# A change to a kernel

A Trainium2 kernel in raw Bass. Each change is traced through the code before it is run; then its result is given, and at the end why.

## The inputs

From the reference program:

~~~python
D_MODEL = 1024
BATCH = 1
SEQ = 256
DEPTH = 1
ATTN_HEADS = 8
HEAD_DIM = D_MODEL // 16
ATTN_WIDTH = ATTN_HEADS * HEAD_DIM
ROPE_DIM = HEAD_DIM // 4
ROPE_THETA = 500000.0
MOBA_BLOCK = 256
MOBA_TOP_K = 3
QUERY_CHUNK = 64
POOL_WINDOWS = (2, 4, 8, 16)
POOL_GROUPS = len(POOL_WINDOWS)
POOL_WIDTH = D_MODEL // 2
POOL_GROUP_DIM = POOL_WIDTH // POOL_GROUPS
N_BRANCHES = 2
IN_WIDTH = 3 * ATTN_WIDTH + POOL_WIDTH + N_BRANCHES * D_MODEL
D_FF = 2816
CONV_WIDTH = 3
EPS = 1e-6
NEG_INF = -1e30
MIX_WIDTH = D_MODEL
CONV_CH = MIX_WIDTH // 2
RWKV_CH = MIX_WIDTH - CONV_CH
RWKV_HEAD = 64
RWKV_HEADS = RWKV_CH // RWKV_HEAD
CONV_WIDTH_2 = 31
LORA_W = 64
LORA_A = 64
LORA_G = 128
RWKV_PROJ = 3 * RWKV_CH + LORA_W + LORA_A + LORA_G
IN_PROJ = 2 * CONV_CH + RWKV_PROJ
RWKV_SPLITS = [RWKV_CH, 2 * RWKV_CH, 3 * RWKV_CH, 3 * RWKV_CH + LORA_W, 3 * RWKV_CH + LORA_W + LORA_A]
PEER_HEADS = 8
PEER_NKEYS = 128
PEER_EXPERTS = PEER_NKEYS * PEER_NKEYS
PEER_DQ = 256
def setup_inputs(seed=0):
    out = dict(first_inputs(seed))
    for name, value in second_inputs(seed + 1).items():
        if name != "x":
            out[name + "_2"] = value
    return out
def setup_inputs(seed=0):
    import zlib
    import numpy as np
    out = dict(_drawn_inputs(seed))
    spreads = {}
    factors = {'norm_mix_g': 4.576,
     'b_gate': 2.944,
     'q_norm_g': 8.0,
     'k_norm_g': 8.0,
     'norm_ffn_g': 3.805,
     'conv_b': 3.99,
     'ada_b_2': 3.942,
     'norm_mix_g_2': 7.234,
     'conv_dw_b_2': 64.0,
     'conv_ln_w_2': 64.0,
     'conv_ln_b_2': 64.0,
     'rwkv_w2_2': 35.688,
     'rwkv_a0_2': 5.326,
     'rwkv_k_k_2': 41.128,
     'rwkv_k_a_2': 5.36,
     'rwkv_gn_w_2': 64.0,
     'rwkv_gn_b_2': 64.0,
     'norm_ffn_g_2': 64.0,
     'final_g_2': 8.066,
     'conv_dw_w_2': 4.813,
     'rwkv_w0_2': 7.643,
     'peer_w_q_2': 8.0,
     'peer_sub_keys_2': 8.0,
     'peer_u_2': 8.0,
     'peer_v_2': 8.0}
    for name, (base, spread) in spreads.items():
        noise = np.random.default_rng([zlib.crc32(name.encode()), seed]).standard_normal(out[name].shape)
        drawn = base * np.exp(spread * noise) if base else spread * noise
        out[name] = __import__('jax').numpy.asarray(drawn.astype(out[name].dtype))
    for name, factor in factors.items():
        out[name] = (out[name] * factor).astype(out[name].dtype)
    return out
~~~

## The kernel

This version passes the check below. Parts that the changes do not touch are left out, as marked.

~~~python
from contextlib import ExitStack
import concourse.bass as bass
from concourse import mybir
F32 = mybir.dt.float32
F32R = mybir.dt.float32r
U32 = mybir.dt.uint32
ACT = mybir.ActivationFunctionType
ALU = mybir.AluOpType
AX = mybir.AxisListType.X
P = 128
TOK = 256
D = 1024
# ... lines 13 to 32 left out
assert W_OUT2 % RING == 0
# ... lines 34 to 36 left out
assert ADA == ADA_EARLY + 32
# ... lines 38 to 41 left out
VECTORS = [
# ... lines 43 to 47 left out
    ("norm_ffn_g_2", 8), ("final_g_2", 8), ("eps", 3),
# ... lines 49 to 55 left out
CONSTS = [
    ("ident", 128), ("ones", 128), ("iota", 128),
    ("head", 128), ("m16u", 128), ("m16l", 128), ("mel", 128), ("msu", 128), ("miu", 128),
    ("eye64", 64), ("reset", 256),
# ... lines 60 to 69 left out
GRAM = [
    (("B", "Z"), [("DU", "m16u")]),
    (("Z", "B"), [("DL", "m16l"), ("EL", "mel")]),
]
NEUMANN = [
    [("DL", "DU", "D2U", "act"), ("DU", "DL", "D2L", "act")],
    [("D2L", "R", "R", "add"), ("D2L", "D2U", "DU", "act")],
    [("D2U", "D2L", "DL", "act"), ("K", "Z", "AK", "msu")],
    [("DL", "R", "R", "add"), ("DU", "DL", "D2L", "act")],
    [("D2L", "R", "R", "add"), ("B", "R", "RB", "miu")],
    [("R", "turn", "D2U", "act"), ("R", "EL", "DU", "copy")],
    [("EL", "R", "DL", "act"), ("EL", "R", "R", "eye")],
    [("DL", "DU", "EL", "act"), ("K", "R", "RK", "miu")],
# ... lines 83 to 99 left out
ACT_TAPS = 20
class Chain:
    def __init__(self, eng, sem):
        self.eng, self.sem, self.n, self.i, self.per, self.n0 = eng, sem, 0, None, 0, 0
    def mark(self, ins):
        ins.then_inc(self.sem, 1)
        self.n += 1
    def wait(self):
        self.eng.wait_ge(self.sem, self.n if self.i is None else self.i * self.per + self.n)
    def after(self, ins):
        self.mark(ins)
        self.wait()
    def enter(self, i, per):
        self.i, self.per, self.n0 = i, per, self.n
    def leave(self, count):
        assert self.n - self.n0 == self.per, (self.n - self.n0, self.per)
        self.n = self.n0 + self.per * count
        self.i = None
def build(nc, ins, out):
    with ExitStack() as ctx:
# ... lines 120 to 126 left out
        bank = [ctx.enter_context(nc.psum_tensor(f"bank{b}", [P, 512], F32)) for b in range(8)]
# ... lines 128 to 145 left out
        def V(name, n=1, at=0):
            return vec[:, COL[name] + at:COL[name] + at + n]
        ident = kept[:, 0:128]
        ones = kept[:, 128:256]
        iota = kept[:, 256:384]
        def C(name, n=None):
            a = CAT[name] - KEPT
            return arena[:, a:a + (n or dict(CONSTS)[name])]
        class Arena:
            def __init__(self, at, end=32768):
                self.at, self.end = at, end
            def __call__(self, n):
                a = self.at
                self.at += n
                assert self.at <= self.end, (self.at, self.end)
# ... lines 161 to 192 left out
        assert A.at <= ada_at
# ... lines 194 to 207 left out
        B = Arena(PAST)
# ... lines 209 to 223 left out
        cy = tiles(B(4 * 286), 4, 286)
        co = tiles(B(4 * TOK), 4)
# ... lines 226 to 231 left out
        rstd2 = B(TOK)
# ... lines 233 to 236 left out
        AK, RB, RK, EL, R_, DU, DL = (unit() for _ in range(7))
        D2U, D2L = (arena[:, PAST + n:PAST + n + 1024].rearrange("p (b h s) -> p b h s", b=4, h=4) for n in (1024, 3072))
        HALF = [slice(0, 64), slice(64, 128)]
        def neu_bank(s, b, k):
            return bank[2 * ((4 * s + b) % 3) + k][:, 0:256]
        def own_taps(f):
            return bank[6 + f // 2][:, (f % 2) * TOK:(f % 2) * TOK + TOK]
        MAT = dict(EL=EL, R=R_, DU=DU, DL=DL, D2U=D2U, D2L=D2L, AK=AK, RB=RB, RK=RK)
        W = Arena(PAST + 3 * 2048, PAST + 4 * 2048)
        m1 = tiles(W(1024), 2, 512)
        m2 = tiles(W(1024), 2, 512)
        W = Arena(PAST + 5 * 2048, PAST + 9 * 2048)
# ... lines 249 to 252 left out
        st = W(1024).rearrange("p (c f j) -> p c f j", c=4, f=4)
        sa = tiles(W(1024), 2, 512)
        yy = tiles(W(1024), 4)
# ... lines 256 to 303 left out
        S = sem
# ... lines 305 to 309 left out
        def _(sp):
# ... lines 311 to 318 left out
            def load_all(b, src, n0, count):
                assert count % RING == 0
# ... lines 321 to 373 left out
        def _(act):
# ... lines 375 to 383 left out
            def splits(b, count):
                assert count % RING == 0
# ... lines 386 to 390 left out
            def load_sqrt():
                act.activation(warm[:, :], V("eps"), ACT.Sqrt)
            def norm(n, shift=None):
                act.wait_ge(S("norm_ssq"), n + 1)
                act.activation(rstd_[:, :], bank[7][:, 0:TOK], ACT.Sqrt, bias=V("eps"), scale=1.0 / D)\
                   .then_inc(S("norm_std"), 1)
                for k in range(KT):
# ... lines 398 to 400 left out
                    else:
                        act.activation(x_hi[:, k], y_[:, k], ACT.Identity, bias=shift[:, k:k + 1])\
# ... lines 403 to 416 left out
            act.activation(csil[:, :], V("c_2", 8), ACT.Silu).then_inc(S("c_wide"), 1)
            act.wait_ge(S("c_wide"), 1)
            for k in range(KT):
                act.activation(c_wide[:, k], ones[:, 0:32], ACT.Copy, scale=csil[:, k:k + 1]).then_inc(S("c_wide"), 1)
# ... lines 421 to 423 left out
            def exps(h):
# ... lines 425 to 428 left out
                act.activation(pex[:, b, 0:128], sm[:, b, 0:128], ACT.Exp, bias=stats[:, 4 * b:4 * b + 1],
                               accum_out=stats[:, 4 * b + 2:4 * b + 3]).then_inc(S("p_exp"), 1)
                act.activation(pex[:, b, 128:384], sm[:, b, 128:384], ACT.Exp, bias=stats[:, 4 * b + 1:4 * b + 2],
# ... lines 432 to 438 left out
            def pool_taken(half):
                act.wait_ge(S("pool_mixed"), half + 1)
                for g in (2 * half, 2 * half + 1):
                    act.activation(pool_out[:, g], bank[6][:, (g % 2) * TOK:(g % 2) * TOK + TOK], ACT.Copy,
                                   scale=V("pool_scale", 1, g)).then_inc(S("pool_out"), 1)
            for j in range(32):
# ... lines 445 to 453 left out
                else:
                    m = act.activation(gates[:, j - 16], src, ACT.Identity, bias=V("b_gate", 1, j - 16))
# ... lines 456 to 459 left out
                if j == 8:
                    act.wait_ge(S("qk_ssq"), 1)
                    act.activation(qk_rstd, bank[2][:, 0:32], ACT.Sqrt, bias=V("eps"), scale=1.0 / 64).then_inc(S("qk_std"), 1)
# ... lines 463 to 506 left out
            def ffn_step(q, i=0):
                b = FFN + 3 * q - 1 if q else FFN
                for h in range(2):
# ... lines 510 to 515 left out
                    act.activation(cv[:, h], bank[h][:, 0:TOK], ACT.Identity, scale=column("conv_w", (2 * q + h) * 3 + 2, 24, i),
                                   bias=column("conv_b", 2 * q + h, 8, i)).then_inc(S("up_taken"), 1)
# ... lines 518 to 542 left out
            def kept_part(n):
                m = n if n < 10 else n - 8
                mix_taken(n, xs[:, m], scale=keep_mu[:, m:m + 1])
# ... lines 546 to 555 left out
            for f in range(4):
                half = slice((f % 2) * TOK, (f % 2) * TOK + TOK)
                act.activation(sw[:, f], bank[2 + f // 2][:, half], ACT.Sigmoid, bias=V("rwkv_w0_2", 1, f)).then_inc(S("decay"), 1)
            for f in range(4):
                half = slice((f % 2) * TOK, (f % 2) * TOK + TOK)
                act.activation(aa[:, f], bank[4 + f // 2][:, half], ACT.Sigmoid, bias=V("rwkv_a0_2", 1, f)).then_inc(S("rate"), 1)
# ... lines 562 to 570 left out
            act.activation(kk_rstd, bank[2][:, 0:16], ACT.Sqrt).then_inc(S("kk_norm"), 1)
            gate_part(11)
            act.wait_ge(S("cum"), 4)
            act.activation(e1[:, :, :], cum[:, :, :], ACT.Exp, scale=-LAMBDA)
            gate_part(12)
            act.activation(e2[:, :, :], cum[:, :, :], ACT.Exp, scale=LAMBDA).then_inc(S("e2"), 1)
            gate_part(13)
            act.wait_ge(S("cum"), 5)
            act.activation(sw[:, :, :], sw[:, :, :], ACT.Exp, scale=-LAMBDA).then_inc(S("e3"), 1)
# ... lines 580 to 587 left out
            def tap_pair(m):
                tap, g = 1 + m // 2, m % 2
                if m >= 3:
                    act.wait_ge(S("tap_added"), m - 2)
                for f in (2 * g, 2 * g + 1):
                    ins_ = act.activation(tap_product[:, 2 * (m % 3) + f % 2], cy[:, f, tap:tap + 256], ACT.Copy,
                                          scale=V("conv_dw_w_2", 1, 31 * f + tap))
                ins_.then_inc(S("tap_made"), 1)
            act.wait_ge(S("conv_in"), 4)
            pair = 0
            for n in range(18, 22):
                kept_part(n)
                tap_pair(pair)
                pair += 1
                for t in range(2):
                    token_major(2 * (n - 18) + t)
            while pair < 8:
                tap_pair(pair)
                pair += 1
            for s, step in enumerate(NEUMANN):
                for b in range(4):
                    for k, (lhs, rhs, dst, how) in enumerate(step):
                        if how != "act":
                            continue
# ... lines 612 to 638 stand in the diff
                               ACT.Copy).then_inc(S("y_out"), 1)
            for f in range(4):
                act.wait_ge(S("ln_y"), f + 1)
                act.activation(co[:, f], co[:, f], ACT.Silu, scale=V("conv_ln_w_2", 1, f), bias=V("conv_ln_b_2", 1, f))\
                   .then_inc(S("conv_silu"), 1)
            act.wait_ge(S("y_centred"), 2)
            act.activation(ysq[:, :, :], yy[:, :, :], ACT.Square).then_inc(S("y_sq"), 1)
            for f in range(4):
                act.wait_ge(S("conv_silu"), f + 1)
                act.activation(x_hi[:, f], co[:, f], ACT.Copy).then_inc(S("mixed_hi"), 1)
            act.wait_ge(S("y_var"), 1)
            act.activation(y_rstd, bank[4][:, 0:16], ACT.Sqrt, bias=V("eps", 1, 1), scale=1.0 / 64).then_inc(S("y_std"), 1)
            for f in range(4):
                act.wait_ge(S("y_done"), f // 2 + 1)
                act.activation(x_hi[:, 4 + f], yf[:, f], ACT.Copy).then_inc(S("mixed_hi"), 1)
            load_sqrt()
            for k in range(KT):
                split(W_OUT2 + k + AHEAD)
# ... lines 657 to 685 left out
            def gates_in(g):
                act.wait_ge(S("hots"), g + 1)
                for k in range(4):
                    m = act.activation(hot[:, g % 2, 0, k], hot[:, g % 2, 0, k], ACT.Copy, scale=gT[:, 4 * g + k:4 * g + k + 1])
# ... lines 690 to 738 left out
            act.activation(arena[:, 4096:4096 + TOK], bank[4][:, 0:TOK], ACT.Sqrt, bias=V("eps"), scale=1.0 / D)\
               .then_inc(S("norm_std"), 1)
        @block.vector
        def _(dve):
# ... lines 743 to 751 left out
            def splits(b, count):
                assert count % RING == 0
# ... lines 754 to 756 left out
            def sum_squares(n, s_):
                dve.wait_ge(S("norm_sq"), KT * (n + 1))
                for w in (4, 2, 1):
                    own.after(dve.tensor_tensor(s_[:, 0:w], s_[:, 0:w], s_[:, w:2 * w], ALU.add))
                dve.sem_inc(S("norm_sum"), 1)
            def norm(n, g, shift=None):
                dve.wait_ge(S("norm_std"), n + 1)
                own.after(dve.reciprocal(rstd_, rstd_))
# ... lines 765 to 782 left out
            norm(0, V("norm_mix_g", 8))
            for j in range(1, AHEAD):
                split(j)
            cosb = C("cos").rearrange("p (a t) -> p a t", a=1)
            sinb = C("sin").rearrange("p (a t) -> p a t", a=1)
            def normed(f):
                dve.wait_ge(S("qk_spread"), f + 1)
                for h, t in enumerate((f, 4 + f)):
                    m = dve.scalar_tensor_tensor(rs[:, t], qkv[:, t], V(("q_norm_g", "k_norm_g")[h]), bank[2 + f][:, h * TOK:h * TOK + TOK],
                                                 ALU.mult, ALU.mult)
                m.then_inc(S("qk_normed"), 1)
            def rotated(f):
                v = [x.rearrange("p (c f) t -> p f c t", c=2)[:, f] for x in (rt, rs, qkv[:, 0:8])]
                dve.wait_ge(S("qk_turned"), f + 1)
                own.mark(dve.tensor_tensor(v[0], bank[2 + f][:, :].rearrange("p (a t) -> p a t", a=2),
                                           sinb.broadcast_to([P, 2, TOK]), ALU.mult))
                own.after(dve.tensor_tensor(v[2], v[1], cosb.broadcast_to([P, 2, TOK]), ALU.mult))
                dve.tensor_tensor(v[2], v[2], v[0], ALU.add).then_inc(S("qk_rotated"), 1)
            def scores(h):
# ... lines 802 to 805 left out
                own.after(dve.scalar_tensor_tensor(sm[:, b], bank[2 + b][:, 0:384], 0.125, C("causal"), ALU.mult, ALU.add))
                own.mark(dve.tensor_reduce(stats[:, 4 * b:4 * b + 1], sm[:, b, 0:128], AX, ALU.max))
                own.after(dve.tensor_reduce(stats[:, 4 * b + 1:4 * b + 2], sm[:, b, 128:384], AX, ALU.max))
                dve.tensor_scalar(stats[:, 4 * b:4 * b + 2], stats[:, 4 * b:4 * b + 2], -1.0, None, ALU.mult)\
                   .then_inc(S("neg_max"), 1)
            def rows(h):
                b = h % 2
                dve.wait_ge(S("p_exp"), 2 * h + 2)
                own.after(dve.reciprocal(stats[:, 8 + 2 * b:10 + 2 * b], stats[:, 4 * b + 2:4 * b + 4]))
                own.mark(dve.tensor_scalar(pex[:, b, 0:128], pex[:, b, 0:128], stats[:, 8 + 2 * b:9 + 2 * b], None, ALU.mult))
# ... lines 816 to 820 left out
            def modulation_cols(g):
                dve.wait_ge(S("ada_turned"), g + 1)
                dve.tensor_tensor(mod[:, 8 * g:8 * g + 8], ada_bank(g)[:, 0:8], V("ada_b_2", 8, 8 * g), ALU.add)\
                   .then_inc(S("ada_read"), 1)
            dve.wait_ge(S("kept_landed"), 16)
            for e in range(2):
                own.mark(dve.tensor_tensor(pick[:, e:e + 1], ident[:, 32 * e:32 * e + 1], ident[:, 64 + 32 * e:65 + 32 * e], ALU.add))
            own.wait()
            dve.sem_inc(S("picks"), 1)
            for j in range(32):
# ... lines 831 to 833 left out
                if j == 9:
                    dve.wait_ge(S("qk_std"), 1)
                    dve.reciprocal(qk_rstd, qk_rstd).then_inc(S("qk_std"), 1)
# ... lines 837 to 866 left out
            for n in range(4):
                v = slice(2 * n, 2 * n + 2)
                dve.wait_ge(S("gated"), n // 2 + 1)
                own.mark(dve.tensor_tensor(mixed[:, v], bank[n][:, :].rearrange("p (a t) -> p a t", a=2), gates[:, v], ALU.mult))
# ... lines 871 to 873 left out
            for n in range(5):
                if n < 4:
                    v = slice(2 * n, 2 * n + 2)
                    w = slice(8 + 2 * n, 10 + 2 * n)
                    dve.wait_ge(S("gated"), 3 + n // 2)
                    own.after(dve.tensor_tensor(mixb[:, :], bank[4 + n][:, :].rearrange("p (a t) -> p a t", a=2), gates[:, w], ALU.mult))
# ... lines 880 to 890 left out
            norm(1, V("norm_ffn_g", 8))
            def ffn_step(q, i=0):
                b = FFN + 3 * q - 1 if q else FFN
                for h in range(2):
                    dve.wait_ge(S("up_taken"), 2 * q + h + 1 + 8 * i)
                    tap = [column("conv_w", (2 * q + h) * 3 + t, 24, i) for t in range(2)]
                    own.mark(dve.scalar_tensor_tensor(cv[:, h], upad[:, h, 1:257], tap[1], cv[:, h], ALU.mult, ALU.add))
                    split(b + h + AHEAD, i, 12)
                    own.wait()
# ... lines 900 to 916 left out
            for n in range(4):
                v = slice(2 * n, 2 * n + 2)
                dve.tensor_tensor(xres[:, v], bank[4 + n][:, :].rearrange("p (a t) -> p a t", a=2), xres[:, v], ALU.add)\
                   .then_inc(S("x_added"), 1)
            dve.scalar_tensor_tensor(gain[:, :], mod[:, 8:16], 1.0, V("norm_mix_g_2", 8), ALU.add, ALU.mult)\
# ... lines 922 to 927 left out
            dve.tensor_scalar(keep_mu, V("rwkv_mu_2", 14), -1.0, 1.0, ALU.mult, ALU.add).then_inc(S("pads_zero"), 1)
            dve.memset(cy[:, :, 0:30], 0.0).then_inc(S("pads_zero"), 1)
            grid = C("m16u", 640).rearrange("p (m s) -> p m s", m=5)
            own.after(dve.tensor_copy(grid[64:128, :, 0:64], grid[64:128, :, 64:128]))
            def shift(n):
                m = n if n < 10 else n - 8
                dve.wait_ge(S("mix_taken"), n + 1 if n < 14 else n - 3)
                dve.scalar_tensor_tensor(xs[:, m, 1:256], bank[n % 2][:, 0:255], V("rwkv_mu_2", 1, m), xs[:, m, 1:256], ALU.mult, ALU.add)\
# ... lines 936 to 944 left out
            for f in range(4):
                dve.tensor_scalar(kk[:, f], xk[:, f], V("rwkv_k_k_2", 1, f), None, ALU.mult).then_inc(S("kk"), 1)
            own.mark(dve.tensor_scalar(gain2[:, :], V("rwkv_k_a_2", 4), -1.0, 1.0, ALU.mult, ALU.add))
            own.mark(dve.scalar_tensor_tensor(gain[:, :], mod[:, 32:40], 1.0, V("norm_ffn_g_2", 8), ALU.add, ALU.mult))
            shift(6)
            shift(7)
            reset = C("reset")
# ... lines 952 to 959 left out
            for f in range(4):
                own.mark(dve.tensor_scalar(bon[:, f], aa[:, f], V("rwkv_k_a_2", 1, f), gain2[:, f:f + 1], ALU.mult, ALU.add))
            own.wait()
            own.after(dve.tensor_tensor(xk, xk, bon[:, :, :], ALU.mult))
            split(MIX + 10 + AHEAD)
            dve.wait_ge(S("kk_norm"), 1)
            own.after(dve.tensor_scalar(kk_rstd, kk_rstd, 1e-12, None, ALU.max))
            dve.reciprocal(kk_rstd, kk_rstd).then_inc(S("kk_norm"), 1)
            split(MIX + 11 + AHEAD)
            for f in range(2):
                dve.wait_ge(S("kk_spread"), f + 1)
                own.mark(dve.tensor_tensor(kk[:, 2 * f:2 * f + 2], bank[2 + f][:, :].rearrange("p (a t) -> p a t", a=2), kk[:, 2 * f:2 * f + 2],
                                           ALU.mult))
            own.wait()
            own.after(dve.tensor_tensor(bf[:, :, :], kk[:, :, :], aa[:, :, :], ALU.mult))
            dve.wait_ge(S("shifted"), 10)
            for f in range(4):
                own.mark(dve.scalar_tensor_tensor(aa[:, f], xr[:, f], V("rwkv_r_k_2", 1, f), xk[:, f], ALU.mult, ALU.mult))
            own.wait()
            dve.sem_inc(S("rk"), 1)
            split(MIX + 12 + AHEAD)
            dve.wait_ge(S("e2"), 1)
            own.mark(dve.tensor_tensor(bf[:, :, :], bf[:, :, :], e2[:, :, :], ALU.mult))
            own.mark(dve.tensor_tensor(kf[:, :, :], xk, e2[:, :, :], ALU.mult))
            own.mark(dve.tensor_tensor(rf[:, :, :], xr, e1[:, :, :], ALU.mult))
            split(MIX + 13 + AHEAD)
            dve.wait_ge(S("e3"), 1)
            own.after(dve.scalar_tensor_tensor(zf[:, :, :].rearrange("p a b -> p (a b)"), kk[:, :, :].rearrange("p a b -> p (a b)"), -1.0,
                                               sw[:, :, :].rearrange("p a b -> p (a b)"), ALU.mult, ALU.mult))
            dve.sem_inc(S("factors"), 1)
            dve.wait_ge(S("gated"), 5)
            for n in range(4):
                dve.wait_ge(chunk_used, MIX + 14 + n + 1)
                own.after(dve.tensor_tensor(cy[:, n, 30:286], bank[n % 2][:, 0:TOK], sgb[:, n], ALU.mult))
                dve.sem_inc(S("conv_in"), 1)
                split(MIX + 14 + n + AHEAD)
            split(MIX + 18 + AHEAD)
            for f in range(4):
                dve.tensor_scalar(co[:, f], cy[:, f, 0:256], V("conv_dw_w_2", 1, 31 * f), V("conv_dw_b_2", 1, f), ALU.mult, ALU.add)\
                   .then_inc(S("own_taps"), 1)
# ... lines 1000 to 1002 left out
            for f in range(2):
                dve.wait_ge(S("bonus_sum"), f + 1)
                own.mark(dve.tensor_tensor(bon[:, 2 * f:2 * f + 2], bank[4 + f][:, :].rearrange("p (a t) -> p a t", a=2), xv[:, 2 * f:2 * f + 2], ALU.mult))
            own.wait()
            dve.sem_inc(S("bonus_read"), 1)
            def mask(name):
                return C(name, 64).rearrange("p (a s) -> p a s", a=1).broadcast_to([P, 4, 64])
            def own_tap(m):
                tap, f = 1 + ACT_TAPS + m // 4, m % 4
                src, w = cy[:, f, tap:tap + 256], V("conv_dw_w_2", 1, 31 * f + tap)
                if m < 4:
                    ins_ = dve.tensor_scalar(own_taps(f), src, w, None, ALU.mult)
                else:
                    dve.wait_ge(S("own_taps"), m + 1)
                    ins_ = dve.scalar_tensor_tensor(own_taps(f), src, w, own_taps(f), ALU.mult, ALU.add)
                ins_.then_inc(S("own_taps"), 1)
            def bonus_gate(f):
                own.after(dve.scalar_tensor_tensor(bon[:, f], bon[:, f], V("rwkv_gn_b_2", 1, f), gg[:, f], ALU.add, ALU.mult))
                own.mark(dve.tensor_scalar(gg[:, f], gg[:, f], V("rwkv_gn_w_2", 1, f), None, ALU.mult))
            dve.wait_ge(S("tok_major"), 8)
            for n, (kind, dst) in enumerate(GRAM):
                for b in range(4):
                    dve.wait_ge(S("gram"), 4 * n + b + 1)
                    src = bank[2 * b + n][:, 0:256].rearrange("p (h s) -> p h s", h=4)
                    for d_, m in dst:
                        ins_ = dve.tensor_tensor(MAT[d_][:, b], src, mask(m), ALU.mult)
# ... lines 1029 to 1036 stand in the diff
                taps += 1
            for s, step in enumerate(NEUMANN):
                for b in range(4):
                    for k, (lhs, rhs, dst, how) in enumerate(step):
                        if how == "act":
                            continue
                        dve.wait_ge(S("neu_prod"), PROD[s, b, k])
                        src = neu_bank(s, b, k).rearrange("p (h s) -> p h s", h=4)
                        if how == "copy":
                            ins_ = dve.tensor_copy(MAT[dst][:, b], src)
                        elif how == "eye":
                            ins_ = dve.tensor_tensor(MAT[dst][:, b], src, mask("eye64"), ALU.add)
                        elif how == "add":
                            ins_ = dve.tensor_tensor(MAT[dst][:, b], src, MAT[rhs][:, b], ALU.add)
                        else:
                            ins_ = dve.tensor_tensor(MAT[dst][:, b], src, mask(how), ALU.mult)
                        ins_.then_inc(S("neu_dve"), 1)
                        if taps < 4 * (30 - ACT_TAPS):
# ... lines 1055 to 1078 stand in the diff
                src = bank[0][:, 0:TOK].rearrange("p (f j) -> p f j", f=4)
                own.after(dve.tensor_tensor(st[:, c + 1], src, decay_of(c), ALU.mult))
                dve.tensor_tensor(st[:, c + 1], st[:, c + 1], u0[:, c], ALU.add).then_inc(S("state"), 1)
            for t in range(2):
                dve.wait_ge(S("sa_prod"), t + 1)
                for e in range(2):
# ... lines 1085 to 1109 stand in the diff
                dve.scalar_tensor_tensor(yy[:, v].rearrange("p a b -> p (a b)"), bank[2 + f][:, :], -1.0 / 64,
                                         yy[:, v].rearrange("p a b -> p (a b)"), ALU.mult, ALU.add).then_inc(S("y_centred"), 1)
            dve.wait_ge(S("y_centred"), 2)
            own.mark(dve.tensor_tensor(yf[:, :, :], yy[:, :, :], gg[:, :, :], ALU.mult))
            dve.wait_ge(S("y_std"), 1)
            dve.reciprocal(y_rstd, y_rstd).then_inc(S("y_std"), 1)
            own.wait()
            for f in range(4):
                dve.wait_ge(S("mixed_hi"), KT + f + 1)
                dve.tensor_tensor(x_lo[:, f], co[:, f], x_hi[:, f].bitcast(F32), ALU.subtract).then_inc(S("mixed_lo"), 1)
            for f in range(2):
                v = slice(2 * f, 2 * f + 2)
                dve.wait_ge(S("y_spread"), f + 1)
                own.after(dve.tensor_tensor(yf[:, v], bank[6 + f][:, :].rearrange("p (a t) -> p a t", a=2), yf[:, v], ALU.mult))
                dve.tensor_tensor(yf[:, v], yf[:, v], bon[:, v], ALU.add).then_inc(S("y_done"), 1)
            for f in range(4):
# ... lines 1126 to 1135 left out
            def top16(values, out_v, out_i):
                own.after(dve.max(out_v[0], values))
                own.after(dve.max_index(out_i[0], out_v[0], values))
                own.after(dve.match_replace(values, out_v[0], values, -3.0e38))
                own.after(dve.max(out_v[1], values))
                own.after(dve.max_index(out_i[1], out_v[1], values))
            idx_u = idx.bitcast(U32)
            pos_u = pos.bitcast(U32)
            for h in range(HEADS):
# ... lines 1145 to 1148 left out
                for a in range(2):
                    c3 = cand[:, a].rearrange("p (x y) -> p x y", x=16)
                    v0 = vals[:, a, 2 * h].rearrange("p (x y) -> p x y", y=1).broadcast_to([P, 16, 16])
                    v1 = vals[:, a, 2 * h + 1].rearrange("p (x y) -> p x y", x=1).broadcast_to([P, 16, 16])
                    own.after(dve.tensor_tensor(c3, v0, v1, ALU.add))
                    top16(cand[:, a], [best[:, a, h, 0:8], best[:, a, h, 8:16]], [pos_u[:, a, h, 0:8], pos_u[:, a, h, 8:16]])
            own.after(dve.tensor_tensor(gate[:, :, :, :], best[:, :, :, :], best[:, :, :, 0:1].broadcast_to([P, 2, 8, 16]), ALU.subtract))
            dve.sem_inc(S("best_shifted"), 1)
            pu = poshu.bitcast(U32)
            own.mark(dve.tensor_copy(idf[:, :, :, :], idx_u[:, :, :, :]))
            own.mark(dve.tensor_scalar(pu[:, 0], pos_u[:, :, :, :], 4, None, ALU.logical_shift_right))
            own.after(dve.tensor_scalar(pu[:, 1], pos_u[:, :, :, :], 15, None, ALU.bitwise_and))
            own.after(dve.tensor_copy(poshl[:, :, :, :, :], pu[:, :, :, :, :]))
            next_split = POOL_SPLITS + AHEAD
            dve.wait_ge(lo_ready, EXP_U + next_split)
            def pick_half(c, a, half):
                q = slice(64 * half, 64 * half + 64)
                at = poshl[:, c, a].rearrange("p h k -> p (h k)")[:, q].rearrange("p (q j) -> p q j", j=1).broadcast_to([P, 64, 16])
                own.after(dve.tensor_tensor(onehot[:, q], iota[:, 0:16].rearrange("p (q j) -> p q j", q=1).broadcast_to([P, 64, 16]),
# ... lines 1168 to 1171 left out
                own.after(dve.tensor_tensor(grid, grid, from_.rearrange("p h (k j) -> p h k j", k=1).broadcast_to([P, 4, 16, 16]), ALU.mult))
                yield
                own.after(dve.tensor_reduce(isel[:, c, a].rearrange("p h k -> p (h k)")[:, q], onehot[:, q], AX, ALU.add))
# ... lines 1175 to 1184 left out
            own.after(dve.tensor_reduce(gsum[:, :, :], gate[:, :, :, :], AX, ALU.add))
            own.after(dve.reciprocal(gsum[:, :, :], gsum[:, :, :]))
            own.after(dve.tensor_tensor(gate[:, :, :, :], gate[:, :, :, :],
                                        gsum.rearrange("p a (h y) -> p a h y", y=1).broadcast_to([P, 2, 8, 16]), ALU.mult))
            dve.sem_inc(S("gate_done"), 1)
            while next_split < TURN_AT + AHEAD + 1:
# ... lines 1191 to 1195 left out
            def hots(g):
                if g >= 2:
                    dve.wait_ge(S("dense"), g - 1)
                e = bank[4][:, :].rearrange("p (c t s) -> p c t s", c=2, s=1)[:, :, 4 * g:4 * g + 4].broadcast_to([P, 2, 4, 128])
                dve.tensor_tensor(hot[:, g % 2], iota.rearrange("p (c k s) -> p c k s", c=1, k=1).broadcast_to([P, 2, 4, 128]), e, ALU.is_equal)\
# ... lines 1201 to 1221 left out
            while next_split <= DENSE_AT + AHEAD:
# ... lines 1223 to 1269 left out
            own.after(dve.reciprocal(fr, fr))
            for k in range(KT):
                own.mark(dve.scalar_tensor_tensor(arena[:, k * TOK:k * TOK + TOK], xres[:, k], V("final_g_2", 1, k), fr, ALU.mult, ALU.mult))
            own.wait()
            dve.sem_inc(S("out_ready"), 1)
        @block.gpsimd
        def _(pool):
# ... lines 1277 to 1284 left out
            own.after(pool.tensor_tensor(pw1[:, :, 1:272], upool[:, :, 1:272], upool[:, :, 0:271], ALU.add))
            own.after(pool.tensor_tensor(pw2[:, 1:4, 3:272], pw1[:, 1:4, 3:272], pw1[:, 1:4, 1:270], ALU.add))
            own.after(pool.tensor_tensor(pw1[:, 2:4, 7:272], pw2[:, 2:4, 7:272], pw2[:, 2:4, 3:268], ALU.add))
            own.after(pool.tensor_tensor(pw2[:, 3:4, 15:272], pw1[:, 3:4, 15:272], pw1[:, 3:4, 7:264], ALU.add))
            ic = C("inv_count").rearrange("p (g t) -> p g t", g=4)
            for g, w in enumerate((pw1, pw2, pw1, pw2)):
                own.mark(pool.tensor_tensor(w[:, g, 16:272], w[:, g, 16:272], ic[:, g], ALU.mult))
            own.wait()
            for g, w in enumerate((pw1, pw2, pw1, pw2)):
                own.mark(pool.tensor_tensor(w[:, g, 16:272], w[:, g, 16:272], upool[:, g, 16:272], ALU.subtract))
            own.wait()
            pool.sem_inc(S("pooled"), 1)
            pool.wait_ge(S("own_taps"), 4)
            for m in range(2 * ACT_TAPS):
                v = slice(2 * (m % 2), 2 * (m % 2) + 2)
                pool.wait_ge(S("tap_made"), m + 1)
# ... lines 1301 to 1306 stand in the diff
                    lo_part(W_Q + p + AHEAD, i)
        @block.tensor
        def _(pe):
            def three(o, w, wl, xh, xl, start, stop_):
                pe.matmul(o, w, xh, start=start, stop=False, skip_group_check=True)
                pe.matmul(o, w, xl, start=False, stop=False, skip_group_check=True)
                return pe.matmul(o, wl, xh, start=False, stop=stop_, skip_group_check=True)
            def reduce(b, o, i=0, per=RING, xh=x_hi, xl=x_lo):
                s = b % RING
                pe.wait_ge(lo_ready, b + 1 + per * i)
                for k in range(KT):
                    c = slice(k * P, k * P + P)
                    m = three(o, w_hi[:, s, c], w_lo[:, s, c], xh[:, k], xl[:, k], k == 0, k == KT - 1)
                m.then_inc(chunk_used, 1)
            def spread(b, banks, xh, xl, first, last, i=0, per=RING):
                s = b % RING
                pe.wait_ge(lo_ready, b + 1 + per * i)
                for n in range(8):
                    c = slice(n * P, n * P + P)
# ... lines 1326 to 1328 left out
            def modulation(n0, n1):
                for n in range(n0, n1):
# ... lines 1331 to 1335 left out
                    for e in range(2):
                        r = slice(64 * (k % 2) + 32 * e, 64 * (k % 2) + 32 * e + 32)
# ... lines 1338 to 1347 left out
            def sum_squares(n, k, s_):
                pe.wait_ge(S("norm_sq"), KT * n + k + 1)
                m = pe.matmul(bank[7][:, 0:TOK], ones, s_[:, k], start=k == 0, stop=k == KT - 1, skip_group_check=True)
                if k == KT - 1:
                    m.then_inc(S("norm_ssq"), 1)
            def sum_summed(n, s_):
                pe.wait_ge(S("norm_sum"), n)
                pe.matmul(bank[7][:, 0:TOK], ones, s_[:, 0], start=True, stop=True).then_inc(S("norm_ssq"), 1)
            def reduce_fresh(b, o, ready, before=0):
                s = b % RING
                pe.wait_ge(lo_ready, b + 1)
                for k in range(KT):
                    pe.wait_ge(S(ready), before + k + 1)
                    c = slice(k * P, k * P + P)
# ... lines 1362 to 1366 left out
            def score(h):
# ... lines 1368 to 1371 left out
                r = slice(p0, p0 + 64)
# ... lines 1373 to 1381 left out
            def attend(h):
# ... lines 1383 to 1388 left out
                v = slice(h * 64, h * 64 + 64)
# ... lines 1390 to 1402 left out
            for j in range(32):
# ... lines 1404 to 1407 left out
                if j == 8:
                    pe.wait_ge(S("consts_landed"), 16)
                    pe.wait_ge(S("qk_sq"), 4)
                    for n in range(8):
                        for t in range(2):
                            m = pe.matmul(bank[2][:, 16 * t + 2 * n:16 * t + 2 * n + 2], sq[:, n, t * P:t * P + P], C("head")[:, 0:65:64],
                                          start=n + t == 0, stop=True, skip_group_check=True)
                    m.then_inc(S("qk_ssq"), 1)
                if j == 9:
                    pe.wait_ge(S("qk_std"), 2)
                    for f in range(4):
                        for h in range(2):
                            for t in range(2):
                                for e in range(2):
                                    at = 16 * t + 8 * h + 2 * f + e
                                    m = pe.matmul(bank[2 + f][64 * e:64 * e + 64, h * TOK + t * P:h * TOK + t * P + P],
                                                  qk_rstd[:, at:at + 1].broadcast_to([P, 64]), ident, start=True, stop=True)
                        m.then_inc(S("qk_spread"), 1)
                if 11 <= j < 15:
                    f = j - 11
                    pe.wait_ge(S("qk_normed"), f + 1)
                    for h in range(2):
                        m = pe.matmul(bank[2 + f][:, h * TOK:h * TOK + TOK], C("rot"), rs[:, 4 * h + f], start=True, stop=True)
# ... lines 1431 to 1530 left out
            def head_sums(o, x):
                for f in range(4):
                    for t in range(2):
                        m = pe.matmul(o[:, 8 * t + 2 * f:8 * t + 2 * f + 2], x[:, f, t * P:t * P + P], C("head")[:, 0:65:64],
                                      start=f + t == 0, stop=True, skip_group_check=True)
                return m
            def head_spread(o, r, f):
                for t in range(2):
                    for e in range(2):
                        at = 8 * t + 2 * f + e
                        m = pe.matmul(o[64 * e:64 * e + 64, (f % 2) * TOK + t * P:(f % 2) * TOK + t * P + P],
                                      r[:, at:at + 1].broadcast_to([P, 64]), ident, start=True, stop=True)
# ... lines 1543 to 1554 left out
            for f in range(4):
                m = pe.matmul(bank[4 + f // 2][:, (f % 2) * TOK:(f % 2) * TOK + TOK], C("head"), aa[:, f], start=True, stop=True)
# ... lines 1557 to 1591 left out
            for s, step in enumerate(NEUMANN):
                for b in range(4):
                    job = 4 * s + b
                    if s == 0:
                        pe.wait_ge(S("gram_masked"), 4 + b + 1)
                    if s == 1:
                        pe.wait_ge(S("neu_start"), b + 1)
# ... lines 1599 to 1617 left out
            def per_head(t):
                for h in range(8):
                    for rc in HALF:
                        yield 2 * t + h % 2, h // 2, rc, slice(h * 64, h * 64 + 64)
            for t in range(2):
                for b, k, rc, v in per_head(t):
                    m = pe.matmul(bank[t][rc, v], R_[rc, b, k], zt[rc, t, v], start=True, stop=True)
# ... lines 1625 to 1629 left out
            for c, rc in enumerate(HALF):
                for t in range(2):
                    for h in range(8):
                        b, k, p0, v = 2 * t + h % 2, h // 2, 64 * (h % 2), slice(h * 64, h * 64 + 64)
                        at = t * TOK + k * 64
                        m = pe.matmul(bank[2 + c][p0:p0 + 64, at:at + 64], zt[rc, t, v], R_[rc, b, k], start=True, stop=True)
                m.then_inc(S("m1T_prod"), 1)
            for t in range(2):
                pe.wait_ge(S("w1"), t + 1)
                pe.wait_ge(S("m1"), t + 1)
                for b, k, rc, v in per_head(t):
                    m = pe.matmul(bank[t][rc, v], R_[rc, b, k], w1[rc, t, v], start=True, stop=True)
                m.then_inc(S("m2_prod"), 1)
            pe.wait_ge(S("m1"), 2)
            pe.wait_ge(S("m1T"), 2)
            for c in range(4):
                t, r = c // 2, slice(64 * (c % 2), 64 * (c % 2) + 64)
                for h in range(8):
                    at = t * TOK + (h // 2) * 64
                    o = bank[2 + c % 2][64 * (h % 2):64 * (h % 2) + 64, at:at + 64]
# ... lines 1650 to 1655 stand in the diff
                for h in range(8):
                    at = t * TOK + (h // 2) * 64
                    o = bank[4 + c % 2][64 * (h % 2):64 * (h % 2) + 64, at:at + 64]
                    v = slice(h * 64, h * 64 + 64)
                    pe.matmul(o, bt[r, t, v], m2[r, t, v], start=True, stop=False)
# ... lines 1661 to 1666 stand in the diff
                    r = slice(64 * (h % 2), 64 * (h % 2) + 64)
                    m = pe.matmul(bank[0][r, (h // 2) * 64:(h // 2) * 64 + 64], phi[r, c, h // 2], st[r, c, h // 2], start=True, stop=True)
                m.then_inc(S("phi_state"), 1)
            pe.wait_ge(S("state"), 3)
            for c in range(4):
                t = c // 2
                for h in range(8):
                    r = slice(64 * (h % 2), 64 * (h % 2) + 64)
                    m = pe.matmul(bank[4 - 2 * t + h % 2][64 * (c % 2):64 * (c % 2) + 64, (h // 2) * 64:(h // 2) * 64 + 64], m1T[r, h // 2, 64 * c:64 * c + 64],
# ... lines 1676 to 1685 stand in the diff
            for h in range(8):
                for t in range(2):
                    for c, rc in enumerate(HALF):
                        r, f, at = HALF[h % 2], h // 2, t * P + 64 * c
# ... lines 1690 to 1699 stand in the diff
                    pe.wait_ge(S("sa"), 2 * t + 2)
                    b, k, v = 2 * t + h % 2, h // 2, slice(h * 64, h * 64 + 64)
                    for left, right in ((sa, RB), (vt, RK)):
                        for c, rc in enumerate(HALF):
                            m = pe.matmul(y_place(h, t, c), left[rc, t, v], right[rc, b, k], start=False, stop=left is vt, skip_group_check=True)
            m.then_inc(S("y_prod"), 1)
            for f in range(4):
                pe.wait_ge(S("y_out"), 2)
                m = pe.matmul(bank[2 + f // 2][:, (f % 2) * TOK:(f % 2) * TOK + TOK], C("head"), yy[:, f], start=True, stop=True)
                if f % 2:
                    m.then_inc(S("y_mean"), 1)
            pe.wait_ge(S("y_sq"), 1)
            head_sums(bank[4], ysq).then_inc(S("y_var"), 1)
            pe.wait_ge(S("y_std"), 2)
            for f in range(4):
# ... lines 1715 to 1772 left out
            def v_step(n, i=0, first=False, last=False):
# ... lines 1774 to 1776 left out
                for a in range(2):
                    t = slice(a * P, a * P + P)
# ... lines 1779 to 1799 left out
            for k in range(KT):
                pe.wait_ge(S("norm_sq"), 4 * KT + k + 1)
                m = pe.matmul(bank[4][:, 0:TOK], ones, arena[:, 2048 + k * TOK:2304 + k * TOK], start=k == 0, stop=k == KT - 1)
            m.then_inc(S("norm_ssq"), 1)
def constants():
# ... lines 1805 to 1807 left out
    c = {"ident": p == f, "ones": np.ones((P, P)), "iota": np.broadcast_to(f, (P, P)), "head": p // 64 == f // 64}
# ... lines 1809 to 1820 left out
    c["eye64"] = p % 64 == np.arange(64)[None, :]
# ... lines 1822 to 1824 left out
    cos, sin = np.ones((64, TOK)), np.zeros((64, TOK))
# ... lines 1826 to 1828 left out
    c["inv_count"] = np.broadcast_to(np.concatenate([1 / np.minimum(t + 1, w) for w in (2, 4, 8, 16)])[None], (P, 4 * TOK))
    c["reset"] = np.broadcast_to((t % 64 != 0)[None], (P, TOK))
# ... lines 1831 to 1833 left out
def kernel(**inputs):
# ... lines 1835 to 1847 left out
    vectors = {
# ... lines 1849 to 1851 left out
        "eps": np.broadcast_to(np.array([[1e-6, 64e-5, 1e-5]], np.float32), (P, 3)),
# ... lines 1853 to 1882 left out
~~~

## The check

Each version is built for the chip and then run in the instruction-level simulator with its race detector on. The run must end, and the outputs must be finite and agree with the reference within bounds. A version can fail by a data race, a semaphore race, a deadlock, NaN or inf, wrong values, a read of memory that it has not written, or a refusal by the build. The simulator fills memory that was never written with NaN and refuses most reads of bytes that still belong to an earlier tile.

## Change 1, to the kernel above

~~~diff
--- before.py
+++ after.py
@@ -612,27 +612,22 @@
                         act.wait_ge(S("neu_prod"), PROD[s, b, k])
                         act.activation(MAT[dst][:, b].rearrange("p a b -> p (a b)"), neu_bank(s, b, k), ACT.Copy)\
                            .then_inc(S("neu_act"), 1)
-                        if pair < 2 * ACT_TAPS - 8 and (s, b) != (9, 3):
+                        if pair < 2 * ACT_TAPS:
                             tap_pair(pair)
                             pair += 1
             for c in range(2):
                 act.wait_ge(S("m1T_prod"), c + 1)
                 act.activation(m1T.rearrange("p f (t c s) -> p c t f s", t=2, c=2)[:, c], bank[2 + c][:, :].rearrange("p (t f s) -> p t f s", t=2, f=4),
                                ACT.Copy).then_inc(S("m1T"), 1)
-            while pair < 2 * ACT_TAPS - 4:
-                tap_pair(pair)
-                pair += 1
             for t in range(2):
                 act.wait_ge(S("m2_prod"), t + 1)
                 act.activation(m2[:, t], bank[t][:, :], ACT.Copy).then_inc(S("m2"), 1)
-            while pair < 2 * ACT_TAPS:
-                tap_pair(pair)
-                pair += 1
+            assert pair == 2 * ACT_TAPS
             act.wait_ge(S("ln_centred"), 4)
             for f in range(4):
                 act.activation(cy[:, f, 0:TOK], co[:, f], ACT.Square).then_inc(S("ln_sq"), 1)
             act.wait_ge(S("ln_var"), 1)
-            act.activation(rstd2, bank[1][:, 0:TOK], ACT.Sqrt, bias=V("eps", 1, 2), scale=1.0 / 512).then_inc(S("ln_std"), 1)
+            act.activation(rstd2, bank[6][:, 0:TOK], ACT.Sqrt, bias=V("eps", 1, 2), scale=1.0 / 512).then_inc(S("ln_std"), 1)
             for f in range(2):
                 act.wait_ge(S("y_prod"), 2)
                 act.activation(yy.rearrange("p f (t c s) -> p c f t s", t=2, c=2)[:, f], bank[4 * f][:, :].rearrange("p (f t s) -> p f t s", f=4, t=2),
@@ -1029,8 +1024,6 @@
                         own.mark(ins_)
                     own.wait()
                     dve.sem_inc(S("gram_masked"), 1)
-            for b in range(4):
-                dve.tensor_tensor(R_[:, b], DU[:, b], mask("eye64"), ALU.add).then_inc(S("neu_start"), 1)
             taps = 0
             while taps < 4:
                 own_tap(taps)
@@ -1055,24 +1048,37 @@
                             own_tap(taps)
                             taps += 1
             assert taps == 4 * (30 - ACT_TAPS)
+            dve.wait_ge(S("tap_added"), 2 * ACT_TAPS)
+            for f in range(2):
+                v = slice(2 * f, 2 * f + 2)
+                dve.wait_ge(S("own_taps"), 4 * (31 - ACT_TAPS))
+                own.mark(dve.tensor_tensor(co[:, v], bank[6 + f][:, :].rearrange("p (a t) -> p a t", a=2), co[:, v], ALU.add))
+            own.wait()
+            dve.sem_inc(S("conv_out"), 1)
             for t in range(2):
                 dve.wait_ge(S("m1_prod"), t + 1)
                 dve.tensor_copy(m1[:, t], bank[t][:, :]).then_inc(S("m1"), 1)
             for t in range(2):
                 dve.wait_ge(S("w1_prod"), t + 1)
                 dve.tensor_copy(w1[:, t], bank[4 + t][:, :]).then_inc(S("w1"), 1)
+            own.mark(dve.memset(st[:, 0], 0.0))
+            for f in range(4):
+                bonus_gate(f)
             for c in range(4):
                 dve.wait_ge(S("phi_prod"), min(c + 3, 4))
                 src = bank[2 + c % 2][:, (c // 2) * TOK:(c // 2) * TOK + TOK].rearrange("p (f j) -> p f j", f=4)
                 dve.tensor_tensor(phi[:, c], src, C("eye64").rearrange("p (a s) -> p a s", a=1).broadcast_to([P, 4, 64]), ALU.add)\
                    .then_inc(S("phi"), 1)
+            dve.wait_ge(S("ln_mean"), 1)
+            for f in range(4):
+                dve.scalar_tensor_tensor(co[:, f], bank[6][:, 0:TOK], -1.0 / 512, co[:, f], ALU.mult, ALU.add).then_inc(S("ln_centred"), 1)
             def decay_of(c):
                 return e1[:, :, 64 * c + 63:64 * c + 64].broadcast_to([P, 4, 64])
             for c in range(4):
                 dve.wait_ge(S("u_prod"), min(c + 3, 4))
                 src = bank[4 + c % 2][:, (c // 2) * TOK:(c // 2) * TOK + TOK].rearrange("p (f j) -> p f j", f=4)
                 own.mark(dve.tensor_tensor(u0[:, c], src, decay_of(c), ALU.mult))
-            own.after(dve.memset(st[:, 0], 0.0))
+            own.wait()
             dve.tensor_copy(st[:, 1], u0[:, 0]).then_inc(S("state"), 1)
             for c in range(1, 3):
                 dve.wait_ge(S("phi_state"), c)
@@ -1085,25 +1091,12 @@
                     half = (x.rearrange("p (f e i) -> p e f i", f=4, e=2)[:, e] for x in (sa[:, t], m2[:, t]))
                     dve.tensor_tensor(next(half), bank[4 - 2 * t + e][:, 0:TOK].rearrange("p (f i) -> p f i", f=4), next(half), ALU.add)\
                        .then_inc(S("sa"), 1)
-            dve.wait_ge(S("tap_added"), 2 * ACT_TAPS)
-            for f in range(2):
-                v = slice(2 * f, 2 * f + 2)
-                dve.wait_ge(S("own_taps"), 4 * (31 - ACT_TAPS))
-                own.mark(dve.tensor_tensor(co[:, v], bank[6 + f][:, :].rearrange("p (a t) -> p a t", a=2), co[:, v], ALU.add))
-            own.wait()
-            dve.sem_inc(S("conv_out"), 1)
-            for f in range(4):
-                bonus_gate(f)
-            own.wait()
-            dve.wait_ge(S("ln_mean"), 1)
-            for f in range(4):
-                dve.scalar_tensor_tensor(co[:, f], bank[1][:, 0:TOK], -1.0 / 512, co[:, f], ALU.mult, ALU.add).then_inc(S("ln_centred"), 1)
+            dve.wait_ge(S("ln_std"), 1)
+            own.after(dve.reciprocal(rstd2, rstd2))
+            for f in range(4):
+                dve.tensor_tensor(co[:, f], co[:, f], rstd2, ALU.mult).then_inc(S("ln_y"), 1)
             for n in range(19, 22):
                 split(MIX + n + AHEAD)
-            dve.wait_ge(S("ln_std"), 1)
-            own.after(dve.reciprocal(rstd2, rstd2))
-            for f in range(4):
-                dve.tensor_tensor(co[:, f], co[:, f], rstd2, ALU.mult).then_inc(S("ln_y"), 1)
             for f in range(2):
                 dve.wait_ge(S("y_mean"), f + 1)
                 v = slice(2 * f, 2 * f + 2)
@@ -1301,6 +1294,11 @@
                 if m >= 2:
                     pool.wait_ge(S("tap_added"), m - 1)
                 pool.tensor_tensor(co[:, v], co[:, v], tap_product[:, 2 * (m % 3):2 * (m % 3) + 2], ALU.add).then_inc(S("tap_added"), 1)
+                if m == 5:
+                    eye = C("eye64").rearrange("p (a s) -> p a s", a=1).broadcast_to([P, 4, 64])
+                    for b in range(4):
+                        pool.wait_ge(S("gram_masked"), b + 1)
+                        pool.tensor_tensor(R_[:, b], DU[:, b], eye, ALU.add).then_inc(S("neu_start"), 1)
             pool.wait_ge(lo_ready, W_Q + AHEAD)
             with pool.Fori(0, (16 + POOL_SPLITS) // RING) as i:
                 for p in range(RING):
@@ -1650,6 +1648,10 @@
                     v = slice(h * 64, h * 64 + 64)
                     m = pe.matmul(o, m1[r, t, v], bt[r, t, v], start=True, stop=True)
                 m.then_inc(S("phi_prod"), 1)
+            pe.wait_ge(S("conv_out"), 1)
+            for f in range(4):
+                m = pe.matmul(bank[6][:, 0:TOK], ones, co[:, f], start=f == 0, stop=f == 3)
+            m.then_inc(S("ln_mean"), 1)
             pe.wait_ge(S("m2"), 2)
             for c in range(4):
                 t, r = c // 2, slice(64 * (c % 2), 64 * (c % 2) + 64)
@@ -1661,6 +1663,10 @@
                     m = pe.matmul(o, kt_[r, t, v], vt[r, t, v], start=False, stop=True)
                 m.then_inc(S("u_prod"), 1)
             pe.wait_ge(S("phi"), 4)
+            pe.wait_ge(S("ln_sq"), 4)
+            for f in range(4):
+                m = pe.matmul(bank[6][:, 0:TOK], ones, cy[:, f, 0:TOK], start=f == 0, stop=f == 3)
+            m.then_inc(S("ln_var"), 1)
             for c in range(1, 3):
                 pe.wait_ge(S("state"), c)
                 for h in range(8):
@@ -1676,10 +1682,6 @@
                                   st[r, c, h // 2], start=True, stop=True)
                 if c % 2:
                     m.then_inc(S("sa_prod"), 1)
-            pe.wait_ge(S("conv_out"), 1)
-            for f in range(4):
-                m = pe.matmul(bank[1][:, 0:TOK], ones, co[:, f], start=f == 0, stop=f == 3)
-            m.then_inc(S("ln_mean"), 1)
             def y_place(h, t, c):
                 f, r = h // 2, HALF[h % 2]
                 return bank[4 * c][r, f * P + t * 64:f * P + t * 64 + 64]
@@ -1690,10 +1692,6 @@
                         m = pe.matmul(y_place(h, t, c), st[r, 2 * t + c, f], rf[r, f, at:at + 64], start=h < 2 and t == 0, stop=False,
                                       skip_group_check=True)
             m.then_inc(S("y_prod"), 1)
-            pe.wait_ge(S("ln_sq"), 4)
-            for f in range(4):
-                m = pe.matmul(bank[1][:, 0:TOK], ones, cy[:, f, 0:TOK], start=f == 0, stop=f == 3)
-            m.then_inc(S("ln_var"), 1)
             pe.wait_ge(S("y_prod"), 1)
             for h in range(8):
                 for t in range(2):
~~~

### Trace

1. The hunks, in order.
 - ACT: the tap cap in the Neumann loop becomes `pair < 2 * ACT_TAPS`. Two trailing `while` loops are replaced by an assert. `rstd2` reads bank 6 instead of bank 1.
 - DVE: the four `R_ = DU + eye64` instructions leave.
 - DVE: the `conv_out` sums move ahead of the `m1` copies. `memset(st[:, 0])` and `bonus_gate` move ahead of `phi`. `ln_centred` moves ahead of `u0` and reads bank 6. The `ln_std`/`ln_y` part moves before three `split` calls.
 - Pool: after tap 5, four adds write `R_` and raise `neu_start`.
 - PE: `ln_mean` goes to bank 6 after `phi_prod`, with the `conv_out` wait. `ln_var` goes to bank 6 after the `phi` wait, with the `ln_sq` wait. Both leave their old places around the `y` matmuls.

2. Tap count. `pair` is 8 on entering the Neumann loop. The printed steps 0 to 7 have 2, 1, 1, 1, 0, 1, 1, 1 "act" entries, so 8, times four b, 32. 8 + 32 = 40 = `2 * ACT_TAPS`, and the cap stops further ones. The assert holds.

3. Can the Pool block stall the taps? `tap_pair(7)` waits `tap_added` 5, and `tap_pair(8)` waits 6. Pool increments `tap_added` to 6 at m = 5 before it waits for `gram_masked`. DVE raises `gram_masked` from PE's gram work and `tok_major` 8, and ACT issues all of that before its Neumann loop. Pool then runs m = 6, which `tap_pair(9)` (wait 7) needs. PE's step 1 wait `neu_start` b + 1 is met. There is no cycle.

4. Pool operands: `R_[:, b]`, `DU[:, b]` and `eye64` are all in SBUF, so the PSUM ban for that engine does not bite. DVE writes DU in gram n = 0, followed by `own.wait()` and `gram_masked` b + 1, which Pool waits for. ACT overwrites `DU[:, b]` in step 1 only after `neu_prod`, and PE's matmuls there wait `neu_start` b + 1, raised when Pool's read is complete. Step 0 writes only D2U and D2L. The block closes.

5. `conv_out`: DVE waits `tap_added` 40 and `own_taps` 44 (4 + 40), both reachable, since ACT and Pool do not need DVE's later work for the taps. Banks 6 and 7 are read, then `own.wait()` precedes the increment. PE's `ln_mean` write into bank 6 follows the `conv_out` wait, so DVE's reads are over.

6. Layer norm chain. PE `ln_mean` → DVE `ln_centred` (reads bank 6) → ACT squares into `cy` → `ln_sq` 4 → PE `ln_var` into bank 6. DVE's reads end before `ln_centred` 4, hence before `ln_sq`. On ACT, `m2` is issued before the `ln_centred` wait, so PE's `m2` wait is met. DVE waits `u_prod` after `ln_centred`, and PE issues `u_prod` before its `ln_sq` wait. No cycle forms. `ln_std` then lets DVE scale `co`; ACT's reads are over by then.

7. `st[:, 0]` memset: marked, then covered by the `own.wait()` after `u0`, ahead of the first `state` increment. `bonus_gate`'s last mark is covered by the same wait before `gg` is used. Which older tile lies under `st` is in left-out lines; nothing printed settles it.

8. Now the waits that left PE. Before the change, after the `sa_prod` matmuls, PE ran `pe.wait_ge(S("conv_out"), 1)`, and DVE raised `conv_out` only after its `sa` loop. That wait also told PE that DVE's `sa` reads were issued and followed by an `own.wait()`. In the new code `conv_out` is raised before `m1`, and PE waits for it before `u_prod`. What, then, protects the banks that the `sa` loop reads?

9. Banks by hand. The `sa_prod` matmuls write `bank[4 - 2 * t + h % 2]`: t = 0 (c = 0, 1) gives banks 4 and 5; t = 1 gives banks 2 and 3. DVE reads, after `sa_prod` t + 1, `bank[4 - 2 * t + e][:, 0:TOK]`: for t = 0, banks 4 and 5. The following y matmuls write `bank[4 * c][r, f * P + t * 64 : ... + 64]`: c = 0 gives bank 0, c = 1 gives bank 4. The first trip, h = 0, t = 0, c = 1, has `start=True` and writes bank 4, partitions 0 to 63, columns 0 to 63. DVE's t = 0, e = 0 instruction reads exactly those bytes.

10. Is any wait between? After the last `sa_prod` increment the printed PE lines are the definition of `y_place` and the loop `for h`, `for t`, `for c, rc`, then the matmul; the hunks and the printed lines between them meet with no gap. The `S("sa")` wait stands after `y_prod`, in the next loop. `pe.wait_ge(S("y_prod"), 1)` is PE's own. The waits before the `sa_prod` matmuls (`state` 3, `ln_sq` 4, `phi` 4) all concern DVE work issued earlier than the `sa` loop. Inside the first y loop no semaphore is awaited.

11. So PE's write of bank 4 and DVE's read of bank 4 at t = 0 have no ordering. PE has only the 16 matmuls of c = 2, 3 between its `sa_prod` 1 and the y write, and DVE starts its reads from the same increment. The Trainium skill's page "PSUM — Partial Sum Buffer" says that the hardware does not arbitrate between two engines in one bank and quadrant, and that a TensorE write against a VectorE read raises `PSUM_COLLISION`. The race detector needs only the absence of an order, which holds on every schedule. Bank 0 is safe: its last DVE read ends before `state` 3.

12. The remaining moves. `ln_std` placed after the `sa` loop, and `y_spread` in bank 6 after `y_std` 2, are both ordered behind ACT's read of bank 6 through `ln_std`.

13. Weighing: the new Pool block, the tap count and the bank 6 chain hold by their waits. The lost side effect of the `conv_out` wait leaves the y matmuls free to overwrite bank 4 under DVE's read for `sa`. The forecast is a data race in PSUM.

Verdict before the run: it fails with a data race (chance of passing: 4 in 100).

### Result

The version failed with a data race.

~~~text
PsumBankConflict: PSUM bank conflict (core 0): PE WRITE(bank4) and the earlier DVE READ(bank4) both use PSUM bank 4, partitions 0-31, and nothing orders them: the earlier instruction is DVE instruction #636 and engine PE is only synchronized with DVE instructions through #635.
Prior Instruction I-4735 : DVE TensorTensor wait:S[sa_prod]>=1 out=[dt.float32@arena_set+16448:[[32768, 128], [128, 4], [1, 64]]] in=[dt.float32@bank4_set:[[512, 128], [1, 256]], dt.float32@arena_set+8256:[[32768, 128], [128, 4], [1, 64]]] op=AluOpType.add  update:S[sa]++1
Current Instruction I-11845 :  PE Matmult out=[dt.float32@bank4_set:[[512, 64], [1, 64]]] in=[dt.float32@arena_set+23800:[[32768, 64], [1, 64]], dt.float32@arena_set+15680:[[32768, 64], [1, 64]]] start_tensor_calc=True stop_tensor_calc=False tile_size=(64, 64) tile_position=(0, 0) 
~~~

## Trying a fix

Steps 8 to 11 found this fault: DVE instruction #636 is the `sa` add at `sa_prod` 1, reading bank 4. PE is synchronized only through #635, so matmul I-11845, the h = 0, c = 1 `y_place` write, needs `sa` 2 first.

~~~diff
--- before.py
+++ after.py
@@ -1683,4 +1683,5 @@
                 if c % 2:
                     m.then_inc(S("sa_prod"), 1)
+            pe.wait_ge(S("sa"), 2)
             def y_place(h, t, c):
                 f, r = h // 2, HALF[h % 2]
~~~

`sa` 2 means that both DVE adds for t = 0 have read banks 4 and 5, so every bank 4 write of the y loop comes later. No cycle forms: DVE needs only `sa_prod` 1 there, already issued. The second y loop keeps its wait for `sa` 4 at t = 1. The remaining risk is an older tile in left-out lines under a moved write such as `st[:, 0]`, or a later fault that this one hid. Chance of passing: 88 in 100.

The patched version passed the check.

The pass confirms that the reported bank 4 pair was the fault on the checked paths; the patched version was not run on a chip. The patch cures it and keeps every move of the change. It orders slightly more than the fault needs: the first c = 0 matmul, into bank 0, now waits too. The wait could instead stand before the first c = 1 matmul. The try's "needs `sa` 2 first" is also too strong: `sa` 1 already means that the bank 4 read is over, since the second add for t = 0 reads bank 5, which the y matmuls do not write. No moved hunk was tested alone.

## Why change 1 failed

In the passing kernel the `conv_out` wait stood before the y matmuls, and its increment stood behind the `sa` loop and behind the `own.wait()` on the `conv_out` sums that followed the loop, so it covered those reads too. The deciding rule, that unordered accesses of two engines to one PSUM bank and partitions conflict, comes from the check. The Trainium skill's PSUM page says that the colliding read mostly gets wrong data, so a chip could go wrong too (not run).

The trace in hindsight. The forecast was right. Steps 8 to 11 decided it: the moved `conv_out` wait, bank 4 on both sides, and no wait between.

Step 9's "reads exactly those bytes" is false: DVE reads 128 partitions by 256 columns, of which the write covers 64 by 64. Its "first trip" is false too: the c = 0 trip comes before, and c = 1 is the first trip that writes bank 4.

Step 10's "all concern DVE work" is false for `ln_sq`, which ACT's Square raises, though it follows DVE's `ln_centred`.

Step 11's "only the 16 matmuls" is false: the c = 0 y matmul into bank 0 also comes before, making 17.

Step 3's "ACT issues all of that" is too wide: PE, not ACT, issues the gram products, and ACT makes the `token_major` calls before its Neumann loop.

Steps 3 and 12 lean on left-out lines (PE's gram products; the matmuls behind `y_spread`), and step 7 leaves open what lies under `st`. The patched version keeps those moves and passes the simulator, which settles them there only.

To carry over. When a semaphore increment is moved earlier, with or without its wait, list the other reads and writes, in PSUM or SBUF, that the old pair happened to order, and check that each later access that conflicts with one of them is still ordered behind it by some other wait, chain of waits or explicit drain.
